# A change to a kernel

A Trainium2 kernel in raw Bass. Each change is traced through the code before it is run; then its result is given, and at the end why.

## The inputs

From the reference program:

~~~python
D_MODEL = 2048
BATCH = 1
SEQ = 256
DEPTH = 1
D_CONV = D_MODEL // 2
CONV_GROUPS = 16
CONV_WIDTH = 3
D_ATTN = D_MODEL - D_CONV
N_HEADS = 8
HEAD_DIM = D_ATTN // N_HEADS
D_MIX = D_CONV + D_ATTN
D_IN = 4 * D_CONV + 4 * D_ATTN
MOBA_BLOCK = 256
MOBA_TOPK = 3
Q_CHUNK = 64
EPS = 1e-6
CONV_WIDTH_2 = D_MODEL // 2
CONV_KERNEL = 31
SSM_WIDTH = D_MODEL // 2
SSM_GROUP = 16
SSM_GROUPS = SSM_WIDTH // SSM_GROUP
SSM_STATE = 64
N_BRANCHES = 2
IN_WIDTH = 2 * CONV_WIDTH_2 + SSM_WIDTH + N_BRANCHES * D_MODEL
PEER_HEADS = 8
PEER_KEYS = 128
PEER_EXPERTS = PEER_KEYS * PEER_KEYS
PEER_QDIM = 256
PEER_HALF = PEER_QDIM // 2
PEER_TOPK = 16
PEER_TOKEN_BLOCK = 128
RMS_EPS = 1e-6
LN_EPS = 1e-5
DT_MIN = 1e-3
DT_MAX = 1e-1
_drawn_inputs = setup_inputs
def setup_inputs(seed=0):
    out = dict(first_inputs(seed))
    for name, value in second_inputs(seed + 1).items():
        if name != "x":
            out[name + "_2"] = value
    return out
def setup_inputs(seed=0):
    import zlib
    import numpy as np
    out = dict(_drawn_inputs(seed))
    spreads = {}
    factors = {'norm_mix_2': 3.772,
     'b_gate_2': 26.162,
     'conv_b_dw_2': 13.373,
     'conv_ln_g_2': 13.105,
     'conv_ln_b_2': 24.348,
     'ssm_a_re_2': 64.0,
     'ssm_a_im_2': 19.653,
     'ssm_log_dt_2': 20.602,
     'ssm_b_re_2': 31.662,
     'ssm_b_im_2': 31.44,
     'ssm_c_re_2': 32.6,
     'ssm_c_im_2': 30.749,
     'norm_final_2': 20.167,
     'norm_ffn_2': 13.841}
    for name, (base, spread) in spreads.items():
        noise = np.random.default_rng([zlib.crc32(name.encode()), seed]).standard_normal(out[name].shape)
        drawn = base * np.exp(spread * noise) if base else spread * noise
        out[name] = __import__('jax').numpy.asarray(drawn.astype(out[name].dtype))
    for name, factor in factors.items():
        out[name] = (out[name] * factor).astype(out[name].dtype)
    return out
~~~

## The kernel

This version passes the check below. Parts that the changes do not touch are left out, as marked.

~~~python
from contextlib import ExitStack, contextmanager
import concourse.bass as bass
import concourse.mybir as mybir
F32 = mybir.dt.float32
F32R = mybir.dt.float32r
I32 = mybir.dt.int32
U32 = mybir.dt.uint32
ALU = mybir.AluOpType
ACT = mybir.ActivationFunctionType
AX_X = mybir.AxisListType.X
P = 128
T = 256
TT = T // P
D = 2048
KD = D // P
HALF = D // 2
KH = HALF // P
HEADS = 8
HEAD_DIM = P
# ... lines 20 to 27 left out
PEER_H, PEER_K, KEYS = 8, 16, 128
HEAD_PARTS = ((0, 1), (1, 4), (4, 8))
# ... lines 30 to 43 left out
ROW = [row_of(s) for s in range(4 * PICKS)]
# ... lines 45 to 47 left out
SLAB = 2048
NSLAB = 4
NHIGH = 2
PSLOTS = 2
SQ = 4
TILE_IN = 0
TILE_OUT = TILE_IN + 64
TILE_IN2 = TILE_OUT + 16
TILE_GATE = TILE_IN2 + 24
TILE_CV = TILE_IN2 + 56
TILE_VG = TILE_CV + 16
TILE_OUT2 = TILE_VG + 32
TILE_WQ = TILE_OUT2 + 16
TILES = TILE_WQ + 16
# ... lines 62 to 77 stand in the diff
    return SPLIT_SLABS[i]
Q0, K0, V0, ZA0, HC0, CG0, BG0, ZC0 = range(0, 64, 8)
GLU0, SIG0, SSM0, GA0, CONV0, LNSQ0 = 0, 8, 16, 24, 8, 56
def gb(n):
    return 40 + n if n < KH else n - KH
def val(u):
    return (8, 12, 48, 52)[u % 4]
BRANCH = [("glu", 0), ("sig", 0), ("glu", 1), ("sig", 1), *(("ssm", n) for n in range(4)),
          *((kind, n) for n in range(2, 8) for kind in ("glu", "sig")), *(("ssm", n) for n in range(4, 8))]
BRANCH_SLAB = {"glu": 0, "sig": KH, "ssm": 2 * KH}
BRANCH_SLOT = {"glu": GLU0, "sig": SIG0, "ssm": SSM0}
SUBT0 = 16
TOPK0 = 48
C_NORM, C_MIX, C_FFN, C_COUT, C_AOUT, C_CONV, C_QG, C_KG = 0, 16, 32, 48, 56, 64, 88, 89
C_GATE, C_CB, C_LNG, C_LNB, C_SKIP = 128, 160, 168, 176, 184
# ... lines 93 to 99 left out
class Chain:
    def __init__(self, eng, sem):
        self.eng, self.sem, self.n, self.base = eng, sem, 0, 0
    def step(self, ins):
        ins.then_inc(self.sem, 1)
        self.n += 1
    def wait(self, but=0):
        self.eng.wait_ge(self.sem, self.base + (self.n - but))
# ... lines 108 to 112 left out
        before = self.n
# ... lines 114 to 118 left out
def build(nc, d):
    ctx = ExitStack()
    with ctx:
        def sb(name, shape, dt=F32):
            return ctx.enter_context(nc.sbuf_tensor(name, shape, dt))
        def sem(name):
            return ctx.enter_context(nc.semaphore(name))
        with nc.sbuf_tensor("weight_low", [P, NSLAB, SLAB], F32R) as w_low, \
                nc.sbuf_tensor("operand_parts", [P, 2, KD, T], F32R) as o_parts, \
                nc.sbuf_tensor("weight_high", [P, NHIGH, SLAB], F32R) as w_high:
            pass
        w_raw = sb("weight_raw", [P, NSLAB, SLAB])
        opnd = sb("operand", [P, 2, KD, T])
        rows_high = sb("rows_high", [P, NHIGH, SLAB])
# ... lines 133 to 141 left out
        norm_ws, params = scan_ws[:, 0:2048], scan_ws[:, 3072:3584]
# ... lines 143 to 149 left out
        normed_in = slots[:, 24:40, :]
# ... lines 151 to 154 left out
        def slot(s, n=1):
            if isinstance(s, int):
                return slots_f[:, s * T:(s + n) * T]
            return slots_f[:, bass.ds(s * T, n * T)]
# ... lines 159 to 195 left out
        rows = [rows_high[:, n, :] for n in range(2)] + [rows_a[:, n * D:(n + 1) * D] for n in range(2)] \
            + [slots_f[:, n * D:(n + 1) * D] for n in range(3, 6)] + [w_raw[:, n, :] for n in range(MORE_ROWS)]
        ps_p = ps[:, 0:PSLOTS, 0:T]
        ps_w = ps[:, 0:PSLOTS, :].rearrange("p a (c t) -> p a c t", c=2)
        ps_m = ps[:, 2:4, :]
        ps_n, ps_s, ps_pt, ps_o = ps[:, 4, :], ps[:, 5, 0:384], ps[:, 6, 0:384], ps[:, 7, 0:T]
        ps_v = ps[:, 0:4, :]
        ps_bu = [ps[:, bank, :] for bank in (4, 5, 6, 7)]
        x_in = [sem(f"x_in{g}") for g in range(4)]
        raw_landed = [sem(f"raw_landed{b}") for b in range(NSLAB)]
        params_in, ssm_in, b_in, c_in, subk_in, gain_in = (sem(n) for n in ("params_in", "ssm_in", "b_in", "c_in", "subk_in", "gain_in"))
        consts_ready, mask_ready, c_signed = sem("consts_ready"), sem("mask_ready"), sem("c_signed")
        consts_set, mask_set = sem("consts_set"), sem("mask_set")
# ... lines 209 to 215 stand in the diff
        squared, sq_summed, acc_summed = sem("squared"), sem("sq_summed"), sem("acc_summed")
        rooted, rstd_ready, h_scaled = sem("rooted"), sem("rstd_ready"), sem("h_scaled")
        dve_step = sem("dve_step")
        bdiag_ready, powers_ready = sem("bdiag_ready"), sem("powers_ready")
        head_squared, head_summed, qk_ready, v_copied, v_turned, v_ready = (
            sem(n) for n in ("head_squared", "head_summed", "qk_ready", "v_copied", "v_turned", "v_ready"))
        scores_done, nmax_ready, exp_ready, probs_ready, probs_turned, pt_ready, out_done, out_ready = (
            sem(n) for n in ("scores_done", "nmax_ready", "exp_ready", "probs_ready", "probs_turned", "pt_ready",
                             "out_done", "out_ready"))
        half_read, zc_silu = sem("half_read"), sem("zc_silu")
        za_silu, yconv_raw, y_final = sem("za_silu"), sem("yconv_raw"), sem("y_final")
        scanned, z_ready, conv_done, centred, ln_scaled, conv_act = (
            sem(n) for n in ("scanned", "z_ready", "conv_done", "centred", "ln_scaled", "conv_act"))
        val_gated, merged = sem("val_gated"), sem("merged")
        picks_ready, best_ready, best_exp, dots_ready, gelu_ready, w_ready, diag_ready = (
            sem(n) for n in ("picks_ready", "best_ready", "best_exp", "dots_ready", "gelu_ready", "w_ready", "diag_ready"))
        zero_ready = sem("zero_ready")
        gathered = [sem(f"gathered{n}") for n in range(ROWS)]
        row_free = [sem(f"row_free{n}") for n in range(ROWS)]
        v_summed, v_read, y_ready, out_squared, out_rooted, normed, stored = (
            sem(n) for n in ("v_summed", "v_read", "y_ready", "out_squared", "out_rooted", "normed", "stored"))
# ... lines 237 to 249 left out
        def _(sp):
            for g in range(4):
                sp.dma_start(x_t[:, 4 * g:4 * g + 4, :], d["x"][:, 4 * g:4 * g + 4, :]).then_inc(x_in[g], 16)
            w_in, w_out, w_in2, w_val, w_gate, w_cv, w_out2, w_q = (d[n] for n in (
                "w_in", "w_out", "w_in_2", "ssm_w_val_2", "ssm_w_gate_2", "conv_w_out_2", "w_out_2", "peer_w_q_2"))
            def load(w, slab, last_tile):
                at = len(slab_ends)
                if at >= NSLAB:
                    sp.wait_ge(proj_done, slab_ends[at - NSLAB])
                sp.dma_start(w_raw[:, at % NSLAB, :], w[slab]).then_inc(raw_landed[at % NSLAB], 16)
                slab_ends.append(last_tile)
            slab_ends = []
            for t in range(32):
                if t == NSLAB:
                    sp.dma_start(b_nat, d["ssm_b"]).then_inc(b_in, 16)
                load(w_in, 4 * KH + t, TILE_IN + t + 1)
            for part in (0, 2, 1, 3):
                for t in range(KH):
                    load(w_in, part * KH + t, TILE_IN + len(slab_ends) + 1)
# ... lines 269 to 273 left out
            for t, (kind, n) in enumerate(BRANCH):
                load(w_in2, BRANCH_SLAB[kind] + n, TILE_IN2 + t + 1)
            for t in range(32):
                load(w_in2, 3 * KH + t, TILE_GATE + t + 1)
            for j in range(8):
                load(w_cv, j, TILE_CV + 2 * j + 2)
            for u in range(8):
                for m, w in enumerate((w_val, w_gate)):
# ... lines 282 to 296 left out
                    sp.dma_start(d["out"][0, t * P:(t + 1) * P, cols], y_tok[:, t, cols]).then_inc(stored, 16)
            sp.wait_ge(stored, 16 * 2 * TT)
        @block.gpsimd
        def _(pool):
            nc.gpsimd.memset(ident[:, :], 0.0).then_inc(consts_set, 1)
            nc.gpsimd.memset(ones[:, :], 1.0).then_inc(consts_ready, 1)
            pool.wait_ge(consts_set, 1)
            nc.gpsimd.affine_select(out=ident[:, :], in_=ident[:, :], compare_op=ALU.not_equal, fill=1.0, base=0,
                                    pattern=[[-1, P]], channel_multiplier=1).then_inc(consts_ready, 1)
            nc.gpsimd.memset(mask, 0.0).then_inc(mask_set, 1)
            pool.wait_ge(mask_set, 1)
            for lo in (0, 2 * P):
# ... lines 309 to 314 stand in the diff
            nc.gpsimd.memset(zero_row, 0.0).then_inc(zero_ready, 1)
            def gather(s, col, table):
                b = ROW[s]
                if USES[s] > 0:
                    pool.wait_ge(row_free[b], USES[s])
                nc.gpsimd.indirect_dma_start(
                    rows[b], None, table, bass.IndirectOffsetOnAxis(ap=picks[:, col:col + 1], axis=0),
                ).then_inc(gathered[b], 16)
            for t in range(TT):
                for v, table in ((0, d["peer_u_2"][0]), (1, d["peer_v_2"][0])):
                    parts = [(*heads, n + 1) for n, heads in enumerate(HEAD_PARTS)] if t == v == 0 \
                        else [(0, PEER_H, len(HEAD_PARTS) + t)]
                    for first, last, ready in parts:
                        pool.wait_ge(picks_ready, ready)
                        for i in range(first * PEER_K, last * PEER_K):
                            s = (2 * t + v) * PICKS + i
                            if UNPACED <= s < EARLY_PICKS:
                                slab = SLAB_WQ + slab_before(s)
                                pool.wait_ge(raw_landed[slab % NSLAB], 16 * (slab // NSLAB + 1))
                            if s == EARLY_PICKS:
                                pool.wait_ge(proj_done, TILES)
                            gather(s, t * PICKS + i, table)
        @block.tensor
        def _(pe):
            slabs = []
            def tile(tile0, t, operand, order=None, ready=None):
                kts = operand.shape[1]
                per = SLAB // kts // P
                n = t % per
                if n == 0:
                    pe.wait_ge(raw_landed[len(slabs) % NSLAB], 16 * (len(slabs) // NSLAB + 1))
                    slabs.append(tile0 + t)
                w = w_raw[:, (len(slabs) - 1) % NSLAB, :].rearrange("p (k n) -> p k n", k=kts)[:, :, n * P:(n + 1) * P]
                pe.wait_ge(proj_freed, tile0 + t + 1)
                order = list(range(kts)) if order is None else order
                for k in order:
                    if ready is not None:
                        pe.wait_ge(*ready(k))
                    mm = nc.tensor.matmul(ps_p[:, t % PSLOTS, :], w[:, k, :], operand[:, k, :], start=(k == order[0]),
                                          stop=(k == order[-1]))
                mm.then_inc(proj_done, 1)
            def split_product(i, sub=0, kts=KD, order=None, ready=None, place=lambda k: k):
                per = SLAB // kts // P
                t = split_tile(i) - (per - 1) + sub
# ... lines 359 to 366 stand in the diff
                pe.wait_ge(proj_freed, t + 1)
                for k in order:
                    if ready is not None:
# ... lines 370 to 376 stand in the diff
            def wide_product(i, order=None, ready=None, place=lambda k: k):
                t = split_tile(i)
                slabs.append(t)
                high = w_high[:, i % NHIGH, :].rearrange("p (k n) -> p k n", k=KD)
                low = w_low[:, split_slab(i) % NSLAB, :].rearrange("p (k n) -> p k n", k=KD)
                out = ps_w[:, t % PSLOTS]
                order = list(range(KD)) if order is None else order
                pe.wait_ge(w_high_ready, i + 1)
                pe.wait_ge(proj_freed, t + 1)
                for k in order:
# ... lines 387 to 393 stand in the diff
            def keep_clock(n):
                for _ in range(n):
                    nc.tensor.matmul(ps_s[:, 0:P], ones[:, :], ident[:, :], start=True, stop=True)
            def misc_bank(m, first):
                pe.wait_ge(misc_freed, m if first else m - 1)
                return ps_m[:, m % 2, :]
            def sum_square(n, count, q0, r):
                if n == 0 and r > 1:
                    pe.wait_ge(rooted, r - 1)
                pe.wait_ge(squared, q0 + n + 1)
                nc.tensor.matmul(ps_n[:, 0:T], ones[:, :], sq[:, n % SQ, :], start=(n == 0),
# ... lines 405 to 414 left out
            for n in [*range(0, 8, 2), *range(8, KD)]:
                if n < 8:
                    pe.wait_ge(x_paired, n // 2 + 1)
                elif n < 12:
# ... lines 419 to 424 left out
            for t in range(24):
                if t < PLAIN:
                    tile(TILE_IN, t, normed_in, ready=(lambda k: (h_scaled, k + 1)) if t == 0 else None)
                else:
                    wide_product(split_in(t), ready=(lambda k: k + 1) if t == PLAIN else None)
# ... lines 430 to 455 left out
            for t in range(8):
                wide_product(split_in(56 + t))
                for n in range(4):
                    if t < 2:
                        sum_square(4 * t + n, KH, 16, 10)
                    elif t in (4, 5):
                        sum_square(4 * (t - 4) + n, KH, 24, 11)
            for t in range(16):
                if t == 0:
                    pe.wait_ge(proj_freed, freed(TILE_OUT))
                wide_product(SPLIT_OUT + t, order=[*range(KH, KD), *range(KH)],
                              ready=(lambda k: KD + (k - KH if k >= KH else k + KH) + 1) if t == 0 else None)
# ... lines 468 to 478 left out
            pe.wait_ge(proj_freed, freed(TILE_IN2))
            def ssm_inputs(a):
                pe.wait_ge(proj_freed, freed(TILE_IN2 + BRANCH.index(("ssm", a)) + 1))
# ... lines 482 to 492 left out
                pe.wait_ge(c_signed, 1)
                for n in range(4):
                    a = 4 * half + n
                    pe.wait_ge(skip_ready, a + 1)
                    nc.tensor.matmul(ps_bu[n][:, 0:T].rearrange("p (j k) -> p j k", j=CHUNK), skip_diag[:, n, :],
                                     slot(SSM0 + a).rearrange("p (k j) -> p j k", j=CHUNK), start=True, stop=False, skip_group_check=True)
                    for c in range(2):
                        for j in range(4):
                            mm = nc.tensor.matmul(ps_bu[n][32 * j:32 * j + 32, 0:T].rearrange("p (j k) -> p j k", j=CHUNK), ct[:, c, a, 32 * j:32 * j + 32],
                                                  xs[:, :, c, 4 * n + j, :], start=False, stop=(c == 1), skip_group_check=True)
                    mm.then_inc(cy_done, 1)
# ... lines 504 to 513 stand in the diff
                split_product(SPLIT_GATE + t)
                if t == SSM_OUT:
                    pe.wait_ge(bu_freed, 16)
                    ssm_outputs(0)
                elif SSM_IN <= t < SSM_IN + 4:
                    ssm_inputs(t - SSM_IN + 4)
                elif t == LN_MEAN:
                    pe.wait_ge(conv_done, 1)
                    pe.wait_ge(rooted, 12)
                    pe.wait_ge(bu_freed, 32)
                    for n in range(KH):
                        mm = nc.tensor.matmul(ps_n[:, 0:T], ones[:, :], slot(CONV0 + n), start=(n == 0), stop=(n == KH - 1))
                    mm.then_inc(centred, 1)
                elif t == LN_VAR:
# ... lines 528 to 532 left out
            for t in range(16):
                tile(TILE_CV, t, slots[:, CONV0:CONV0 + KH, :], ready=(lambda k: (conv_act, k + 1)) if t == 0 else None)
# ... lines 535 to 537 left out
            for i in range(16):
                for m in range(2):
                    split_product(SPLIT_VG + i, m, KH, ready=(lambda k: O_Z + k + 1) if i == m == 0 else None)
            pe.wait_ge(proj_freed, freed(TILE_OUT2))
            for t in range(16):
                wide_product(SPLIT_OUT2 + t, ready=(lambda k: O_OUT2 + k + 1) if t == 0 else None, place=lambda k: (k + KH) % KD)
# ... lines 544 to 563 left out
            for n in range(16):
                tile(TILE_WQ, n, op_b, ready=(lambda k: (h_scaled, 2 * KD + k + 1)) if n == 0 else None)
# ... lines 566 to 587 left out
                                          skip_group_check=True)
                mm.then_inc(v_summed, 1)
        @block.scalar
        def _(act):
            def act_copy(dst, src):
                return nc.scalar.activation(dst, src, ACT.Copy)
            act.dma_start(params, d["params"]).then_inc(params_in, 16)
            act.dma_start(ssm_raw, d["ssm_rates"]).then_inc(ssm_in, 16)
            act.wait_ge(eps_ready, 2)
            def split_high(i):
                s = split_slab(i)
                act.wait_ge(raw_landed[s % NSLAB], 16 * (s // NSLAB + 1))
# ... lines 600 to 605 stand in the diff
                nc.scalar.activation(sq[:, n % SQ, :], src, ACT.Square).then_inc(squared, 1)
            def root(r, q_end, width, eps=eps_c, summed=sq_summed):
                act.wait_ge(summed, q_end)
                if r > 1:
                    act.wait_ge(rstd_ready, r - 1)
                nc.scalar.activation(sdev[:, 0:T], ps_n[:, 0:T], ACT.Sqrt, bias=eps, scale=1.0 / width).then_inc(rooted, 1)
            def half_out(t):
                act.wait_ge(proj_done, TILE_IN + t + 1)
                act_copy(slot(t), ps_w[:, t % PSLOTS, 0, :]).then_inc(half_read, 1)
            def read_out(tile0, n, dst, func=ACT.Copy, **kw):
                act.wait_ge(proj_done, tile0 + (n + 1))
                return nc.scalar.activation(dst, ps_p[:, n % PSLOTS, :], func, **kw).then_inc(proj_freed, 1)
# ... lines 618 to 626 left out
            split_high(split_in(PLAIN))
            for k in range(KD):
                act.wait_ge(h_scaled, k + 1)
                act_copy(o_high[:, k, :], normed_in[:, k, :]).then_inc(o_high_ready, 1)
            split_high(split_in(PLAIN + 1))
            for t in range(24):
                if t >= PLAIN:
                    half_out(t)
                    split_high(split_in(t + 2))
            act.wait_ge(proj_freed, freed(24))
            def head_inputs(head):
# ... lines 638 to 640 left out
                act_copy(att_v, slot(head + V0)).then_inc(v_copied, 1)
            def one_head(head):
                act.wait_ge(head_summed, head + 1)
                act.wait_ge(rstd_ready, head + 1)
                nc.scalar.activation(sdev, ps_n, ACT.Sqrt, bias=eps_c, scale=1.0 / HEAD_DIM).then_inc(rooted, 1)
                t = 24 + 4 * head
                half_out(t)
                split_high(split_in(t + 2))
                half_out(t + 1)
                split_high(split_in(t + 3))
                for j, (lo, hi) in enumerate(((0, P), (P, 3 * P))):
                    act.wait_ge(nmax_ready, head + 1)
                    nc.scalar.activation(att_p[:, lo:hi], att_s[:, lo:hi], ACT.Exp, bias=att_nmax[:, j:j + 1],
                                         scale=HEAD_DIM ** -0.5, accum_out=att_sum[:, j:j + 1]).then_inc(exp_ready, 1)
                half_out(t + 2)
                split_high(split_in(t + 4))
                act.wait_ge(probs_turned, head + 1)
                act_copy(att_pt, ps_pt).then_inc(pt_ready, 1)
# ... lines 659 to 661 left out
                split_high(split_in(t + 5))
                act.wait_ge(proj_freed, freed(24))
                act.wait_ge(out_done, head + 1)
                act_copy(slot(head + Q0), ps_o).then_inc(out_ready, 1)
# ... lines 666 to 673 left out
            for t in range(8):
                if t == 4:
                    act.wait_ge(yconv_raw, 1)
                for n in range(4):
                    if t < 2:
                        square(4 * t + n, 16, slot(Q0 + 4 * t + n))
                    elif t in (4, 5):
# ... lines 681 to 684 left out
                split_high(split_in(56 + t + 2))
# ... lines 686 to 689 left out
                elif t == 2:
                    nc.scalar.activation(slot(ZA0, KH), slot(ZA0, KH), ACT.Silu).then_inc(za_silu, 1)
                elif t == 5:
# ... lines 693 to 695 left out
            for k in range(KD):
                if k == 0:
                    act.wait_ge(proj_done, TILE_OUT)
                    act.wait_ge(y_final, 1)
                elif k >= KH:
                    act.wait_ge(y_final, k - KH + 2)
                src, dst = (Q0 + k, KH + k) if k < KH else (HC0 + k - KH, k - KH)
                act_copy(o_high[:, dst, :], slot(src)).then_inc(o_high_ready, 1)
                if k == 2:
                    conv_gate(7)
                elif k == KH + 3:
                    split_high(SPLIT_OUT + 1)
            def out_squares(tile0, split0, q0, beside=None):
                for n in range(KD):
                    if n == KD - 1:
                        nc.scalar.activation(small[:, 52:53], eps_c, ACT.Sqrt)
                    if n < KD - 2:
                        split_high(split0 + n + 2)
                    act.wait_ge(proj_freed, freed(tile0 + n + 1))
# ... lines 715 to 717 left out
            def ssm_matrices(n):
                if 4 <= n < 8:
                    u = n - 4
                    act.wait_ge(misc_done, M_B + u + 1)
                    act_copy(bt[:, u // 2, 4 * (u % 2):4 * (u % 2) + 4, :].rearrange("p a b -> p (a b)"),
                             ps_m[:, u % 2, :]).then_inc(misc_freed, 1)
                elif n == 12:
                    act.wait_ge(c_in, 16)
                    c_im = ct[:, 1].rearrange("p a b -> p (a b)")
                    nc.scalar.activation(c_im, c_im, ACT.Copy, scale=-1.0).then_inc(c_signed, 1)
            out_squares(TILE_OUT, SPLIT_OUT, 32, ssm_matrices)
            root(12, 1, D, summed=acc_summed)
            for k in range(KD):
                act.wait_ge(h_scaled, KD + k + 1)
                act_copy(o_high[:, k, :], normed_in[:, k, :]).then_inc(o_high_ready, 1)
            def ssm_inputs(a):
                act.wait_ge(bu_done, a + 1)
                for j in range(4):
                    act_copy(xs[:, :, :, (4 * a + j) % HPAIRS, :].rearrange("p j c k -> p c j k"),
                             ps_bu[j].rearrange("p (c k j) -> p c j k", c=2, k=CHUNKS)).then_inc(bu_freed, 1)
            def skip_matrix(a):
                nc.scalar.activation(skip_diag[:, a % 4, :], ident[:, :], ACT.Copy, scale=params[:, C_SKIP + a:C_SKIP + a + 1]).then_inc(skip_ready, 1)
            def ssm_gelu(a):
                act.wait_ge(cy_done, a + 1)
                nc.scalar.activation(slot(SSM0 + a).rearrange("p (k j) -> p k j", j=CHUNK),
                                     ps_bu[a % 4][:, 0:T].rearrange("p (j k) -> p k j", j=CHUNK),
                                     ACT.Gelu_apprx_tanh).then_inc(z_ready, 1)
            def z_high(a):
                act.wait_ge(z_ready, a + 1)
# ... lines 747 to 770 stand in the diff
                    for a in range(4):
                        ssm_gelu(a)
                elif t == LN_MEAN:
                    act.wait_ge(centred, 1)
                    nc.scalar.activation(sdev[:, 0:T], ps_n[:, 0:T], ACT.Copy, scale=1.0 / HALF).then_inc(rooted, 1)
                elif t == LN_SQUARE:
                    act.wait_ge(centred, 2)
                    for k in range(KH):
                        nc.scalar.activation(slot(LNSQ0 + k), slot(CONV0 + k), ACT.Square).then_inc(squared, 1)
                elif t == LN_VAR:
                    root(14, 56, HALF, ln_eps_c)
                elif t == LN_OUT:
                    for k in range(KH):
                        act.wait_ge(ln_scaled, k + 1)
                        nc.scalar.activation(slot(CONV0 + k), slot(CONV0 + k), ACT.Silu,
                                             bias=params[:, C_LNB + k:C_LNB + k + 1]).then_inc(conv_act, 1)
            for t in range(16):
                read_out(TILE_CV, t, conv_out(t).rearrange("p a t -> p (a t)"))
                if t < 4:
                    z_high(t)
                elif t < 8:
                    skip_matrix(t)
                elif t in (11, 13):
                    split_high(SPLIT_VG + (t - 11) // 2)
# ... lines 795 to 798 left out
            def merged_high(n):
                act.wait_ge(merged, n + 1)
                act_copy(o_high[:, (n + KH) % KD, :], slot(GA0 + n)).then_inc(o_high_ready, 1)
            for t in range(32):
# ... lines 803 to 805 left out
                read_out(TILE_VG, t, slot(val(u) + m), ACT.Copy if m < 2 else ACT.Sigmoid)
                if t % 2 == 1:
                    split_high(SPLIT_VG + t // 2 + 2)
# ... lines 809 to 811 left out
            act.wait_ge(proj_done, TILE_OUT2)
# ... lines 813 to 816 left out
            def scores_out(h):
                m = M_S[h]
                act.wait_ge(misc_done, m + 1)
                act_copy(x_f.rearrange("p (t a) -> p t a", t=TT)[:, :, 2 * h * KEYS:2 * (h + 1) * KEYS],
                         ps_m[:, m % 2, :].rearrange("p (t a) -> p t a", t=TT)).then_inc(misc_freed, 1)
            def tokens_out(u):
                act.wait_ge(misc_done, M_TOK[u] + 1)
                dst, t, g = (y_tok, h_tok)[u // 8], (u // 4) % 2, u % 4
                act_copy(dst[:, t, 512 * g:512 * g + 512], ps_m[:, M_TOK[u] % 2, :]).then_inc(misc_freed, 1)
            for u in range(8):
                tokens_out(u)
            for n in range(16):
                read_out(TILE_WQ, n, slot(n))
# ... lines 830 to 837 left out
            for t in range(TT):
# ... lines 839 to 841 left out
                for i in range(0, PICKS, 2):
# ... lines 843 to 845 left out
                    nc.scalar.activation(diag[:, i // 2 % 16, :], ident[:, :], ACT.Copy,
                                         scale=pick_w[:, t * P + i:t * P + i + 1]).then_inc(diag_ready, 1)
# ... lines 848 to 851 left out
                nc.scalar.activation(out_sd[:, t:t + 1], out_ss[:, t:t + 1], ACT.Sqrt, bias=eps_c, scale=1.0 / D).then_inc(out_rooted, 1)
# ... lines 853 to 855 left out
        def _(dve):
# ... lines 857 to 867 left out
            for n in range(4):
                v.tensor_tensor(x_sq[:, n, :], x_t[:, 12 + n, :], x_t[:, 12 + n, :], ALU.mult).then_inc(x_squared, 1)
            dve.wait_ge(params_in, 16)
            def sum_out(t):
                if t < PLAIN:
                    dve.wait_ge(proj_done, TILE_IN + t + 1)
                    v.tensor_copy(slot(t), ps_p[:, t % PSLOTS, :]).then_inc(proj_freed, 1)
                else:
                    dve.wait_ge(half_read, t - PLAIN + 1)
                    v.tensor_tensor(slot(t), slot(t), ps_w[:, t % PSLOTS, 1, :], ALU.add).then_inc(proj_freed, 1)
            def input_tile(t):
# ... lines 879 to 884 stand in the diff
            def invert_root(r):
                dve.wait_ge(rooted, r)
                v.reciprocal(rstd[:, 0:T], sdev[:, 0:T]).then_inc(rstd_ready, 1)
                dve.wait_ge(rstd_ready, r)
            def scale_residual(r, c0, operand):
                invert_root(r)
                for k in range(KD):
                    v.scalar_tensor_tensor(out=operand[:, k, :], in0=x_t[:, k, :], scalar=params[:, k + c0:k + c0 + 1],
                                           in1=rstd[:, 0:T], op0=ALU.mult, op1=ALU.mult).then_inc(h_scaled, 1)
            scale_residual(1, C_NORM, normed_in)
            for k in range(KD):
                dve.wait_ge(o_high_ready, k + 1)
                v.tensor_tensor(o_low[:, k, :], normed_in[:, k, :], o_high[:, k, :], ALU.subtract).then_inc(o_low_ready, 1)
# ... lines 898 to 995 left out
            while n < CHUNK:
# ... lines 997 to 999 left out
                for c, (p, q, op) in enumerate(((by_re, by_im, ALU.subtract), (by_im, by_re, ALU.add))):
# ... lines 1001 to 1012 left out
            for c, (p, q, op) in enumerate(((f_re, f_im, ALU.subtract), (f_im, f_re, ALU.add))):
# ... lines 1014 to 1023 left out
            def conv_tap(tap):
                lag = 2 - tap
                for n in range(KH):
                    w = params[:, C_CONV + tap * KH + n:C_CONV + tap * KH + n + 1]
# ... lines 1028 to 1036 left out
            for head in range(HEADS):
# ... lines 1038 to 1041 left out
                for c, (s0, gain) in enumerate(((Q0, C_QG), (K0, C_KG))):
                    v.scalar_tensor_tensor(out=att_qk[:, c * T:(c + 1) * T], in0=slot(head + s0),
                                           scalar=params[:, gain:gain + 1], in1=rstd[:, c * T:(c + 1) * T],
# ... lines 1045 to 1056 left out
                for j, (lo, hi) in enumerate(((0, P), (P, 3 * P))):
# ... lines 1058 to 1064 left out
                elif head == HEADS - 1:
# ... lines 1066 to 1073 left out
            def norm_branch(r, s0, c0, tile=None):
                invert_root(r)
                for n in range(KH):
                    if n == 4 and tile is not None:
                        sum_out(tile)
                    own.step(v.scalar_tensor_tensor(out=slot(s0 + n), in0=slot(s0 + n), scalar=params[:, c0 + n:c0 + n + 1],
# ... lines 1080 to 1087 left out
            split_low(split_in(63))
# ... lines 1089 to 1094 left out
            split_low(SPLIT_OUT)
# ... lines 1096 to 1098 left out
            for k in range(KD):
                src, dst = (Q0 + k, KH + k) if k < KH else (HC0 + k - KH, k - KH)
                dve.wait_ge(o_high_ready, KD + k + 1)
                v.tensor_tensor(o_low[:, dst, :], slot(src), o_high[:, dst, :], ALU.subtract).then_inc(o_low_ready, 1)
                if k == 4:
                    gated(7)
            split_low(SPLIT_OUT + 1)
            def add_residual(tile0, split0, q0):
                for n in range(KD + 2):
                    if n < KD:
                        dve.wait_ge(proj_done, tile0 + n + 1)
# ... lines 1110 to 1114 left out
                    elif n > 3:
# ... lines 1116 to 1118 left out
                    if n < KD - 2:
                        split_low(split0 + n + 2)
            add_residual(TILE_OUT, SPLIT_OUT, 32)
            scale_residual(12, C_MIX, normed_in)
            def operand_low(count, src, dst):
                dve.wait_ge(o_high_ready, count)
                v.tensor_tensor(o_low[:, dst, :], src, o_high[:, dst, :], ALU.subtract).then_inc(o_low_ready, 1)
            own.wait()
            dve.wait_ge(h_scaled, 2 * KD)
# ... lines 1128 to 1157 left out
            def conv(first, count, low, lags):
                for n in range(first, first + count):
                    dve.wait_ge(proj_freed, freed(TILE_IN2 + BRANCH.index(("sig", n)) + 1))
                    own.step(v.tensor_tensor(slot(GLU0 + n), slot(GLU0 + n), slot(SIG0 + n), ALU.mult))
                for lag in range(TAPS2):
                    for n in range(first, first + count):
                        own.wait(count - 1)
                        w = params[:, C_TAP + (TAPS2 - 1 - lag) * KH + n:C_TAP + (TAPS2 - 1 - lag) * KH + n + 1]
                        u, y = slot(GLU0 + n), slot(CONV0 + n)
                        if lag == 0:
                            own.step(v.tensor_scalar(y, u, w, params[:, C_CB + n:C_CB + n + 1], ALU.mult, ALU.add))
# ... lines 1169 to 1171 left out
                    if lag in lags:
                        split_low(SPLIT_GATE + low + lags.index(lag))
# ... lines 1174 to 1180 left out
            def scale_conv():
# ... lines 1182 to 1184 left out
                for n in range(KH):
                    v.scalar_tensor_tensor(out=slot(CONV0 + n), in0=slot(CONV0 + n), scalar=params[:, C_LNG + n:C_LNG + n + 1],
                                           in1=ln_rstd, op0=ALU.mult, op1=ALU.mult).then_inc(ln_scaled, 1)
            def gate_conv(u):
                dve.wait_ge(proj_freed, freed(TILE_CV + 2 * u + 2))
                own.step(v.tensor_tensor(slots[:, GA0 + 2 * u:GA0 + 2 * u + 2, :], slots[:, GA0 + 2 * u:GA0 + 2 * u + 2, :],
                                         conv_out(2 * u, 2), ALU.mult))
            def beside_scan(j):
                if j in LOW_STEPS:
                    split_low(SPLIT_GATE + 19 + LOW_STEPS.index(j))
                elif j == 5:
                    centre()
                elif j == 10:
                    scale_conv()
            def gate_values(u):
                dve.wait_ge(proj_freed, freed(TILE_VG + 4 * u + 4))
                own.do(v.tensor_tensor(slot(val(u), 2), slot(val(u), 2), slot(val(u) + 2, 2), ALU.mult))
                v.tensor_tensor(slot(gb(2 * u), 2), slot(gb(2 * u), 2), slot(val(u), 2), ALU.mult).then_inc(val_gated, 1)
                dve.wait_ge(val_gated, u + 1)
                own.wait()
                v.tensor_tensor(slot(GA0 + 2 * u, 2), slot(GA0 + 2 * u, 2), slot(gb(2 * u), 2), ALU.add).then_inc(merged, 2)
            def merged_low(n):
                operand_low(O_OUT2 + n + 1, slot(GA0 + n), (n + KH) % KD)
# ... lines 1208 to 1217 stand in the diff
            conv(6, 2, 12, LOW_LAGS[2])
            v.tensor_copy(small[:, 43:44], small[:, 0:1]).then_inc(conv_done, 1)
            scan(1)
            split_low(SPLIT_VG)
            for a in range(4, 8):
                operand_low(O_Z + a + 1, slot(SSM0 + a), a)
            split_low(SPLIT_VG + 1)
            for u in range(4, 8):
                gate_conv(u)
            for u in range(8):
                split_low(SPLIT_VG + 2 * u + 2)
# ... lines 1229 to 1231 left out
                split_low(SPLIT_VG + 2 * u + 3)
# ... lines 1233 to 1240 left out
            def best16(src, val, idx):
                n = range(len(src))
                for half in range(2):
                    at = slice(8 * half, 8 * half + 8)
                    for m in n:
                        own.step(v.max(val[m][:, at], src[m]))
                    own.wait()
                    for m in n:
                        own.step(v.max_index(idx[m][:, at], val[m][:, at], src[m]))
                    if half == 0:
                        for m in n:
                            own.step(v.match_replace(src[m], val[m][:, at], src[m], -3.0e38))
# ... lines 1253 to 1263 left out
            def experts(t, first, last):
                own.wait()
                dve.wait_ge(zero_ready, 1)
                n, at = (last - first) * PEER_K, slice(first * PEER_K, last * PEER_K)
                keys = slice(first * 2 * PEER_K, last * 2 * PEER_K)
                own.step(v.tensor_scalar(tk_hi[:, at], tk_pos[:, at], 4, None, ALU.logical_shift_right))
                own.step(v.tensor_scalar(tk_lo[:, at], tk_pos[:, at], 15, None, ALU.bitwise_and))
                own.do(v.tensor_copy(tk_if[:, keys], tk_iu[:, keys]))
                own.step(v.tensor_copy(tk_hif[:, at], tk_hi[:, at]))
                own.do(v.tensor_copy(tk_lof[:, at], tk_lo[:, at]))
# ... lines 1274 to 1276 left out
                for c, (pos, e) in enumerate(((tk_hif, tk_e1), (tk_lof, tk_e2))):
                    own.do(v.tensor_tensor(hot, pos[:, at].unsqueeze(2).broadcast_to([P, n, 16]),
                                           iota16.unsqueeze(1).broadcast_to([P, n, 16]), ALU.is_equal))
                    own.do(v.tensor_tensor(hot4, hot4, i4[:, :, c, :].unsqueeze(2).broadcast_to([P, last - first, PEER_K, 16]), ALU.mult))
                    own.do(v.tensor_reduce(e[:, at], hot, AX_X, ALU.add))
                ids = picks[:, t * P + first * PEER_K:t * P + last * PEER_K]
                ins = v.scalar_tensor_tensor(out=ids, in0=tk_e1[:, at], scalar=float(KEYS), in1=tk_e2[:, at], op0=ALU.mult, op1=ALU.add)
# ... lines 1284 to 1292 left out
            def dot_row(t, i):
                s = 2 * t * PICKS + i
                b, at = ROW[s], t * P + i
                dve.wait_ge(gathered[b], 16 * (USES[s] + 1))
                v.scalar_tensor_tensor(out=rows[b], in0=rows[b], scalar=1.0, in1=h_tok[:, t, :], op0=ALU.mult,
                                       op1=ALU.mult, accum_out=dots[:, at:at + 1]).then_inc(row_free[b], 1)
# ... lines 1299 to 1306 left out
            def add_row(t, i):
                s = (2 * t + 1) * PICKS + i
                b, at = ROW[s], t * P + i
                dve.wait_ge(gathered[b], 16 * (USES[s] + 1))
                v.scalar_tensor_tensor(out=y_tok[:, t, :], in0=rows[b], scalar=pick_w[:, at:at + 1], in1=y_tok[:, t, :],
# ... lines 1312 to 1344 left out
            for i in range(1, PICKS, 2):
# ... lines 1346 to 1348 left out
                elif i == 8 * PEER_H + 7:
# ... lines 1350 to 1352 left out
            for i in range(PICKS):
                if i == 8:
                    finish(0)
                elif i == 12:
# ... lines 1357 to 1364 left out
_DIRECT = ["w_in", "w_out", "w_in_2", "conv_w_out_2", "ssm_w_val_2", "ssm_w_gate_2", "w_out_2", "peer_w_q_2", "peer_u_2", "peer_v_2",
           "norm_final_2"]
_IN_SLABS = ("w_in", "w_out", "w_in_2", "conv_w_out_2", "ssm_w_val_2", "ssm_w_gate_2", "w_out_2", "peer_w_q_2")
def in_slabs(w):
    kts = w.shape[0] // P
    n = SLAB // kts
    return w.reshape(kts, P, w.shape[1] // n, n).transpose(2, 1, 0, 3).reshape(-1, P, SLAB)
def by_partition(a):
    return a.reshape(-1, P).T
def turned(inputs, np):
    params = np.zeros((P, 512), np.float32)
    columns = {C_NORM: "norm_gain", C_MIX: "norm_mix_2", C_FFN: "norm_ffn_2", C_COUT: "conv_out_gain", C_AOUT: "attn_out_gain",
               C_CONV: "conv_w", C_QG: "q_norm_gain", C_KG: "k_norm_gain", C_GATE: "b_gate_2", C_CB: "conv_b_dw_2",
               C_LNG: "conv_ln_g_2", C_LNB: "conv_ln_b_2", C_SKIP: "ssm_d_2", C_TAP: "conv_w_dw_2"}
    for c, name in columns.items():
        a = by_partition(inputs[name][0])
        params[:, c:c + a.shape[1]] = a
# ... lines 1382 to 1387 left out
    for n, name in enumerate(("ssm_c_re_2", "ssm_c_im_2")):
# ... lines 1389 to 1391 left out
    return {"x": inputs["x"][0].T.reshape(KD, P, T).transpose(1, 0, 2), "params": params, "ssm_rates": rates, "ssm_b": b, "ssm_c": c,
            "peer_sub_keys_2": inputs["peer_sub_keys_2"][0].transpose(3, 0, 1, 2).reshape(P, 16, KEYS)}
def kernel(**inputs):
# ... lines 1395 to 1401 left out
    for name, a in laid_out.items():
        a = np.ascontiguousarray(a)
        arrays[f"in_{name}"] = a
        aps[name] = nc.dram_tensor(f"in_{name}", a.shape, mybir.dt.from_np(a.dtype), kind="ExternalInput").ap()
    aps["out"] = nc.dram_tensor("out_y", (1, T, D), F32, kind="ExternalOutput").ap()
# ... lines 1407 to 1409 left out
~~~

## The check

Each version is built for the chip and then run in the instruction-level simulator with its race detector on. The run must end, and the outputs must be finite and agree with the reference within bounds. A version can fail by a data race, a semaphore race, a deadlock, NaN or inf, wrong values, a read of memory that it has not written, or a refusal by the build. The simulator fills memory that was never written with NaN and refuses most reads of bytes that still belong to an earlier tile.

## Change 1, to the kernel above

~~~diff
--- before.py
+++ after.py
@@ -62,16 +62,19 @@
 PLAIN = 2
 SPLIT_OUT = 64 - PLAIN
 SPLIT_BRANCH = SPLIT_OUT + 16
-SPLIT_GATE = SPLIT_BRANCH + 4
+SPLIT_GATE = SPLIT_BRANCH + 22
 SPLIT_VG = SPLIT_GATE + 32
 SPLIT_OUT2 = SPLIT_VG + 16
-SPLIT_AT = 6
-SPLIT_SLABS = [*range(PLAIN, 80), *range(80 + SPLIT_AT, 80 + SPLIT_AT + 4), *range(80 + 24, 80 + 56), *range(80 + 56 + 8, 80 + 56 + 8 + 32)]
-SPLIT_TILES = [*range(TILE_IN + PLAIN, TILE_IN2), *range(TILE_IN2 + SPLIT_AT, TILE_IN2 + SPLIT_AT + 4), *range(TILE_GATE, TILE_CV),
+PLAIN2 = 2
+SPLIT_SLABS = [*range(PLAIN, 80), *range(80 + PLAIN2, 80 + 56), *range(80 + 56 + 8, 80 + 56 + 8 + 32)]
+SPLIT_TILES = [*range(TILE_IN + PLAIN, TILE_IN2), *range(TILE_IN2 + PLAIN2, TILE_CV),
                *range(TILE_VG + 1, TILE_OUT2, 2), *range(TILE_OUT2, TILE_WQ)]
+LOW_BY_DMA = [*range(SPLIT_BRANCH, SPLIT_GATE), *range(SPLIT_GATE, SPLIT_VG, 2)]
 O_OUT, O_GATE, O_Z, O_OUT2 = KD, 2 * KD, 3 * KD, 3 * KD + KH
 def split_in(t):
     return t - PLAIN
+def lows_by_vector(i):
+    return i + 1 - sum(j <= i for j in LOW_BY_DMA)
 def split_tile(i):
     return SPLIT_TILES[i]
 def split_slab(i):
@@ -209,7 +212,8 @@
         eps_ready = sem("eps_ready")
         x_paired, x_squared = sem("x_paired"), sem("x_squared")
         proj_done, proj_freed = sem("proj_done"), sem("proj_freed")
-        w_high_ready, w_low_ready = sem("w_high_ready"), sem("w_low_ready")
+        w_high_ready, w_low_ready, minus_high = sem("w_high_ready"), sem("w_low_ready"), sem("minus_high")
+        low_landed = [sem(f"low_landed{n}") for n in range(NHIGH)]
         o_high_ready, o_low_ready = sem("o_high_ready"), sem("o_low_ready")
         misc_done, misc_freed = sem("misc_done"), sem("misc_freed")
         bu_done, bu_freed, cy_done, skip_ready = sem("bu_done"), sem("bu_freed"), sem("cy_done"), sem("skip_ready")
@@ -309,6 +313,12 @@
                 nc.gpsimd.affine_select(out=mask[:, lo:lo + P], in_=mask[:, lo:lo + P], compare_op=ALU.is_ge,
                                         fill=-3.0e38, base=0, pattern=[[-1, P]],
                                         channel_multiplier=1).then_inc(mask_ready, 1)
+            for n, i in enumerate(LOW_BY_DMA):
+                t = split_tile(i) - TILE_IN2
+                kind, m = BRANCH[t] if t < len(BRANCH) else ("gate", t - len(BRANCH))
+                pool.wait_ge(minus_high, n + 1)
+                nc.gpsimd.dma_start(rows_high[:, i % NHIGH, :], d["w_in_2"][BRANCH_SLAB.get(kind, 3 * KH) + m],
+                                    accum_op=ALU.add).then_inc(low_landed[i % NHIGH], 16)
             pool.wait_ge(merged, KD)
             nc.gpsimd.iota(iota16, pattern=[[1, 16]], base=0, channel_multiplier=0,
                            allow_small_or_imprecise_dtypes=True).then_inc(zero_ready, 1)
@@ -359,8 +369,9 @@
                 if sub == 0:
                     slabs.append(t)
                 at = split_slab(i) % NSLAB
-                high, low = (w.rearrange("p (k n) -> p k n", k=kts)[:, :, sub * P:(sub + 1) * P]
-                             for w in (w_high[:, i % NHIGH, :], w_low[:, at, :]))
+                by_dma = i in LOW_BY_DMA
+                parts = (w_low[:, at, :], w_high[:, i % NHIGH, :]) if by_dma else (w_high[:, i % NHIGH, :], w_low[:, at, :])
+                high, low = (w.rearrange("p (k n) -> p k n", k=kts)[:, :, sub * P:(sub + 1) * P] for w in parts)
                 out = ps_p[:, (t - TILE_IN) % PSLOTS, :]
                 order = list(range(kts)) if order is None else order
                 pe.wait_ge(w_high_ready, i + 1)
@@ -370,7 +381,10 @@
                         pe.wait_ge(o_low_ready, ready(k))
                     nc.tensor.matmul(out, high[:, k, :], o_high[:, place(k), :], start=(k == order[0]), stop=False)
                     nc.tensor.matmul(out, high[:, k, :], o_low[:, place(k), :], start=False, stop=False)
-                pe.wait_ge(w_low_ready, i + 1)
+                if by_dma:
+                    pe.wait_ge(low_landed[i % NHIGH], 16 * sum(j <= i and (i - j) % NHIGH == 0 for j in LOW_BY_DMA))
+                else:
+                    pe.wait_ge(w_low_ready, lows_by_vector(i))
                 for k in order:
                     mm = nc.tensor.matmul(out, low[:, k, :], o_high[:, place(k), :], start=False, stop=(k == order[-1]))
                 mm.then_inc(proj_done, 1)
@@ -387,7 +401,7 @@
                     if ready is not None:
                         pe.wait_ge(o_low_ready, ready(k))
                     nc.tensor.matmul(out, high[:, k, :], o_parts[:, :, place(k), :], start=(k == order[0]), stop=False)
-                pe.wait_ge(w_low_ready, i + 1)
+                pe.wait_ge(w_low_ready, lows_by_vector(i))
                 for k in order:
                     mm = nc.tensor.matmul(out[:, 1, :], low[:, k, :], o_high[:, place(k), :], start=False, stop=(k == order[-1]))
                 mm.then_inc(proj_done, 1)
@@ -504,10 +518,10 @@
             pe.wait_ge(misc_freed, M_B + 4)
             first = BRANCH.index(("ssm", 0)) + 1
             for t in range(len(BRANCH)):
-                if SPLIT_AT <= t < SPLIT_AT + 4:
-                    split_product(SPLIT_BRANCH + t - SPLIT_AT, ready=(lambda k: O_GATE + k + 1) if t == SPLIT_AT else None)
+                if t < PLAIN2:
+                    tile(TILE_IN2, t, normed_in, ready=(lambda k: (h_scaled, KD + k + 1)) if t == 0 else None)
                 else:
-                    tile(TILE_IN2, t, normed_in, ready=(lambda k: (h_scaled, KD + k + 1)) if t == 0 else None)
+                    split_product(SPLIT_BRANCH + t - PLAIN2, ready=(lambda k: O_GATE + k + 1) if t == PLAIN2 else None)
                 if first <= t < first + 4:
                     ssm_inputs(t - first)
             for t in range(32):
@@ -600,6 +614,23 @@
                 if i >= NHIGH:
                     act.wait_ge(proj_done, split_tile(i - NHIGH) + 1)
                 act_copy(w_high[:, i % NHIGH, :], w_raw[:, s % NSLAB, :]).then_inc(w_high_ready, 1)
+            def split_minus_high(i):
+                s = split_slab(i)
+                act.wait_ge(raw_landed[s % NSLAB], 16 * (s // NSLAB + 1))
+                act.wait_ge(proj_done, split_tile(i - NHIGH) + 1)
+                nc.scalar.activation(w_high[:, i % NHIGH, :], w_raw[:, s % NSLAB, :], ACT.Copy, scale=-1.0).then_inc(minus_high, 1)
+            def split_in_place(i):
+                s = split_slab(i)
+                act_copy(w_low[:, s % NSLAB, :], w_raw[:, s % NSLAB, :]).then_inc(w_high_ready, 1)
+            def read_and_split(i, tile0, n, dst, func=ACT.Copy, **kw):
+                if i in LOW_BY_DMA:
+                    split_minus_high(i)
+                    read_out(tile0, n, dst, func, **kw)
+                    split_in_place(i)
+                else:
+                    read_out(tile0, n, dst, func, **kw)
+                    if i < SPLIT_VG:
+                        split_high(i)
             def square(n, q0, src):
                 if q0 + n >= SQ:
                     act.wait_ge(sq_summed, q0 if n < SQ else q0 + n - SQ + 1)
@@ -747,24 +778,16 @@
                 act_copy(o_high[:, a, :], slot(SSM0 + a)).then_inc(o_high_ready, 1)
             first = BRANCH.index(("ssm", 0)) + 1
             for t, (kind, n) in enumerate(BRANCH):
-                read_out(TILE_IN2, t, slot(BRANCH_SLOT[kind] + n), ACT.Sigmoid if kind == "sig" else ACT.Copy)
-                if t in (SPLIT_AT - 3, SPLIT_AT - 2):
-                    split_high(SPLIT_BRANCH + t - SPLIT_AT + 3)
-                elif t in (SPLIT_AT, SPLIT_AT + 1):
-                    split_high(SPLIT_BRANCH + t - SPLIT_AT + 2)
+                read_and_split(SPLIT_BRANCH + t, TILE_IN2, t, slot(BRANCH_SLOT[kind] + n), ACT.Sigmoid if kind == "sig" else ACT.Copy)
                 if first <= t < first + 4:
                     ssm_inputs(t - first)
                 elif first + 4 <= t < first + 8:
                     if t == first + 4:
                         act.wait_ge(rstd_ready, 12)
                     skip_matrix(t - first - 4)
-                if t >= len(BRANCH) - 2:
-                    split_high(SPLIT_GATE + t - (len(BRANCH) - 2))
             for t in range(32):
                 dst = slot(GA0 + t) if t < KD else slot(gb(t - KD))
-                read_out(TILE_GATE, t, dst, ACT.Sigmoid, bias=params[:, C_GATE + t:C_GATE + t + 1])
-                if t < 30:
-                    split_high(SPLIT_GATE + t + 2)
+                read_and_split(SPLIT_GATE + t + 2, TILE_GATE, t, dst, ACT.Sigmoid, bias=params[:, C_GATE + t:C_GATE + t + 1])
                 if SSM_IN <= t < SSM_IN + 4:
                     ssm_inputs(t - SSM_IN + 4)
                 elif t == SSM_OUT + 1:
@@ -879,6 +902,8 @@
                 sum_out(t - 2)
                 split_low(split_in(t))
             def split_low(i):
+                if i in LOW_BY_DMA:
+                    return
                 s = split_slab(i)
                 dve.wait_ge(w_high_ready, i + 1)
                 v.tensor_tensor(w_low[:, s % NSLAB, :], w_raw[:, s % NSLAB, :], w_high[:, i % NHIGH, :], ALU.subtract).then_inc(w_low_ready, 1)
@@ -1208,10 +1233,7 @@
             for k in range(KD):
                 operand_low(O_GATE + k + 1, normed_in[:, k, :], k)
             conv(0, 1, 0, ())
-            split_low(SPLIT_BRANCH)
             conv(1, 1, 0, ())
-            for n in range(1, 4):
-                split_low(SPLIT_BRANCH + n)
             scan(0)
             conv(2, 2, 0, LOW_LAGS[0])
             conv(4, 2, 5, LOW_LAGS[1])
~~~

### Trace

1. Hunks in order.
- Constants: `SPLIT_GATE` 82→100, `SPLIT_VG` 132, `PLAIN2`=2; branch tiles 2..23 become split; `LOW_BY_DMA` = 78..99 and 100,102,..130 (38 entries).
- `lows_by_vector`: count of vector lows up to i.
- New semaphores `minus_high`, `low_landed[0..1]`.
- Pool: 38 accumulating DMAs from `w_in_2` into `rows_high[:, i % 2]`.
- `split_product`: operands swap for `by_dma`; `low_landed` wait or `lows_by_vector`.
- `wide_product`: `w_low_ready` target renumbered.
- PE branch loop: t<2 plain, the rest split.
- ACT: `split_minus_high`, `split_in_place`, `read_and_split`.
- ACT branch and gate loops use `read_and_split`.
- `split_low` returns early for DMA items.
- DVE: four `split_low(SPLIT_BRANCH+n)` calls removed.

2. Aliases. The `with ...: pass` block frees `w_low`, `o_parts`, `w_high`; then `w_raw`, `opnd`, `rows_high` are allocated with the same shapes in the same order. So `w_low` shares bytes with `w_raw`, and `w_high` with `rows_high`. For a DMA item: `w_high` gets −round(w), the DMA adds w, leaving the low part; `w_low` gets round(w) in place. The swap `(w_low, w_high)` as (high, low) matches this arithmetic.

3. Indices. `TILE_IN2`=80, `TILE_GATE`=104, `TILE_CV`=136. `SPLIT_SLABS`: 78 entries (2..79), then 82..135 (54 entries), so i=78 → slab 82, tile 82; i=100 → 104; i=131 → 135; i=132 begins the VG group, equal to `SPLIT_VG`. Slab of i in this range is i+4. SP loads branch t as slab 80+t, gate t as 104+t. PE: t=2 → i=78, tile 82. Pool: i=78 gives t=2, `BRANCH[2]`=("glu",1), source slab 1, the same slab SP loads for t=2; i=100 gives t=24, ("gate",0), slab `3*KH`=24. All agree.

4. ACT lookahead. Branch t splits i=78+t (tile 82+t) and reads tile 80+t. At t=0 `split_minus_high(78)` waits `raw_landed[2]` ≥ 16·21 and `proj_done` ≥ `split_tile(76)+1` = 79. At t=2, i=80 waits `proj_done` ≥ 83, tile 82, the same tile `read_out` needs. At t=23, i=101 is odd: `read_out`, then `split_high(101)`. Gate t=29: i=131, `split_high`; t=30,31: i=132,133 fail `i < SPLIT_VG`, as the old `t < 30`. `w_high_ready` rises once per i in order 78..131, so PE's `i + 1` holds.

5. Does slab 82 arrive for t=0? SP waits `proj_done` ≥ `slab_ends[78]`; by the pattern of the printed loads that is 79, already met. The `w_out` loads are in lines left out. No cycle: tile 82 needs `split_in_place(78)`, which needs only tile 80 done; tile 80 is plain.

6. `low_landed` counts. i=78: slot 0, 16; i=79: slot 1, 16; i=99: eleven odd entries, 176; i=100: twelve even, 192; i=130: 27·16=432. Can two DMAs be in flight on one semaphore? DMA i+2 waits `minus_high`, which waits `proj_done` of tile i, whose last matmuls waited the full `low_landed` count of i. That chain excludes it, and also orders the overwrite of `w_high` slot after PE's reads. `pool.wait_ge(minus_high, n+1)` follows ACT's order of increments.

7. `w_low_ready`. DVE produces 78 lows for i ≤ 77; `lows_by_vector(101)` = 102−23 = 79, i=132 → 133−38 = 95 = 78+16+1. Consistent, given the passing code calls `split_low(SPLIT_GATE+j)` in order.

8. The in-place write against the minus-high read. `split_minus_high(i)` reads `w_raw[:, s % 4]`; two ACT instructions later `split_in_place(i)` writes the same bytes through `w_low`. What orders the write after that read? `split_in_place` has no wait. Between them stands only `act.wait_ge(proj_done, tile0 + n + 1)`. At branch t=0 that is tile 80 done; PE's plain tile 80 waits `raw_landed`, `proj_freed`, `h_scaled`, none of which derives from `minus_high`. For t=1 it is plain tile 81, and for t ≥ 2 tile 80+t is i−2, whose PE waits see `minus_high` only up to i−2. No `act.wait_ge(minus_high, ...)` exists. What remains is queue order: the Trainium skill, "PSUM — Partial Sum Buffer", states the ScalarE queue is strict FIFO. The same-engine warning in the Trainium skill, "VectorE: DVE Perf Modes", is measured for read after write and says one intervening DVE op removes it; on write after read within one engine the Trainium skill does not say. Here the pair is write after read with one ScalarE instruction between, and the write cannot start before the earlier read has been dispatched. This is the weakest new ordering, though no cross-engine access is involved.

9. `w_high` slot writes. `split_minus_high(78)` overwrites slot 0 last used by i=76. DVE's `split_low(76)` read it; PE waited `w_low_ready` for 76 before `proj_done` 79, and ACT waits that. For `split_high(101)`, slot 1 was written by DMA 99; `proj_done` of tile 103 follows `low_landed[1]` ≥ 176. Ordered.

10. SP reload of the `w_raw` slot: slab s+4 waits `proj_done` ≥ s+1, after PE read `w_low` of slab s, which followed `w_high_ready`, raised by `split_in_place` after the minus-high in FIFO order. Nothing else reads that slot, as DVE skips it.

11. Operand readiness. PE t=2 waits `o_low_ready` ≥ `O_GATE+k+1`; DVE issues those `operand_low` calls before `conv(0,...)`, and ACT's `o_high` copies precede the branch loop. `conv(0,1)` waits sig 0 (plain tile 81); `conv(1,1)` waits tile 83, whose weight low comes by DMA. DVE `split_low(101)` sits in `conv(2,2,...)`, and waits `w_high_ready` 102 from ACT t=23, which needs tiles ≤103, all DMA-fed or plain. In the old code gate highs 0 and 1 also came at t=22,23. Lines 1128–1157 (`scan`) are left out.

12. Pool order. The DMA loop precedes `pool.wait_ge(merged, KD)`; its last wait, `minus_high` 38, comes at gate t=28, before `merged` can be reached. Nothing printed needs Pool between `mask_ready` and there. Gathers into `rows_high` follow `merged`, long after tile 134.

13. Legality. Accumulate is issued from GpSimd, which the Trainium skill, "DMA: Bandwidth & Descriptors", requires; source and destination are both F32, shape [128, 2048], so no cast; the increment is 16. The destination is named `rows_high` while ACT wrote it as `w_high`, and PE reads as a float32r operand bytes whose last writer is an F32 DMA. Whether the build accepts a float32r matmul operand produced under an F32 name, or the simulator counts the accumulate's read under `rows_high` as another tensor's bytes, is not decided by printed lines; `split_in_place` reads `w_raw` after PE-era `w_low` writes only following a fresh DMA under `w_raw`. The accumulate, however, reads `rows_high` bytes that no instruction has written under that name: the first gather comes later, and the only prior writers use `w_high`. Likewise PE reads `w_high` after a `rows_high` write.

14. Weighing. Counts, indices and waits all close, with no cycle. Two risks remain. The float32r operand in the low pass is last written by an unrounded F32 DMA; this would be met at build, ahead of anything else, but rests on a builder check. The write after read of step 8 is covered only by ScalarE queue order and occurs on every schedule at branch t=0, with no semaphore from `minus_high` to `split_in_place`; the rest of the printed kernel guards its same-engine hazards with explicit waits such as `own.wait()`. The forecast is that the race detector reports this pair on `w_raw` slot 2.

Verdict before the run: it fails with a data race (chance of passing: 40 in 100).

### Result

The version read memory that it had not written, or went out of bounds.

~~~text
RuntimeError: Attempt to read data for sbuf tensor rows_high (id: 11) accessed memory that's potentially conflicting with
  - weight_high (line 131, 
~~~

## Trying a fix

Step 13 found this: the accumulating DMA reads `rows_high` (id 11) where `split_minus_high` wrote through `w_high`, the message's `weight_high`, allocated on line 131 of the changed file. The text is cut there. The DMA must name `w_high`, as its writer and PE reader do.

~~~diff
--- before.py
+++ after.py
@@ -318,5 +318,5 @@
                 kind, m = BRANCH[t] if t < len(BRANCH) else ("gate", t - len(BRANCH))
                 pool.wait_ge(minus_high, n + 1)
-                nc.gpsimd.dma_start(rows_high[:, i % NHIGH, :], d["w_in_2"][BRANCH_SLAB.get(kind, 3 * KH) + m],
+                nc.gpsimd.dma_start(w_high[:, i % NHIGH, :], d["w_in_2"][BRANCH_SLAB.get(kind, 3 * KH) + m],
                                     accum_op=ALU.add).then_inc(low_landed[i % NHIGH], 16)
             pool.wait_ge(merged, KD)
~~~

All three accesses now use one name, and the low part is written as float32r, as the matmul reads it. The new risk is that the F32 source makes this a casting accumulate, which the build may refuse. Step 8's write after read is a lesser risk: in `best16`, `match_replace` overwrites `src` after `max_index` with no wait between, and that passes. Passing is more likely than not. Chance of passing: 66 in 100.

The patched version passed the check.

The run confirms that the accumulate into `w_high` builds, simulates and gives values within bounds, without a reported race; the patched version was not run on a chip. The patch removes the name fault at the one `dma_start`, for all 38 DMAs. For that fault it only quiets the check: the DMA touches the same bytes in the same order, and the one thing that changes in the program is the dtype of the destination. It adds no wait and keeps the whole change. What it gives up is the F32 destination: step 13's "so no cast" no longer holds. No other printed place needs mending.

## Why change 1 failed

The rule that decides the case comes from the check's description and the message: bytes last written under one tensor name may, for most reads, not be read under another that shares them. An accumulating DMA counts as a reader of its destination, as the Trainium skill's page on DMA states.

Before the change the Pool gathers wrote `rows[b]` before `dot_row` and `add_row` read it, and no printed line read `rows_high` while its bytes still held a split weight.

The refused read would fetch the intended, ordered bytes on a chip, so only the checker objects to it. The repair makes the destination float32r, which the same page counts as a cast; whether the low part differs on a chip is not run.

The trace in hindsight. Step 13 stated the fault: "The accumulate, however, reads `rows_high` bytes that no instruction has written under that name". The same step set it aside as "not decided by printed lines", although the check's description says that the simulator "refuses most reads of bytes that still belong to an earlier tile". Step 2 had the alias, and the printed kernel writes each name before reading it: `split_low` writes `w_low` for PE.

Step 14 said "Two risks remain" and omitted this one, certain at i=78. It ranked step 8 first. The patched version keeps `split_in_place` without a wait on `minus_high`, and no race was reported. Step 14 was also wrong that the rest of the printed kernel guards its same-engine hazards with explicit waits: in `best16`, `match_replace` overwrites `src` after `max_index` reads it, with no wait between. The other risk of step 14, a refusal at build of a float32r operand last written by an F32 DMA, did not occur either: the failing version was built and stopped at a read in the simulator.

Step 4's "tile 82+t" holds. The counts 192, 432, 79 and 95 recount correctly.

To carry over. When a change adds an accumulating DMA into SBUF bytes that carry two tensor names, count the destination as a read and check that the last writer of those bytes used the same name as the DMA. Check in the same way that whatever reads the sum uses the name that the DMA wrote.
